# A change to a kernel

A Trainium2 kernel in raw Bass. Each change is traced through the code before it is run; then its result is given, and at the end why.

## The inputs

From the reference program:

~~~python
D_MODEL = 1024
BATCH = 1
SEQ = 256
DEPTH = 1
MEM_LEN = 256
HEAD_DIM = 64
LRU_WIDTH = D_MODEL // 2
LRU_BLOCKS = 8
LRU_BLOCK_W = LRU_WIDTH // LRU_BLOCKS
CONV_W = 4
LRU_C = 8.0
MOBA_HEADS = 4
MOBA_WIDTH = MOBA_HEADS * HEAD_DIM
MOBA_BLOCK = 256
MOBA_TOPK = 3
Q_CHUNK = 128
MEM_HEADS = 4
MEM_WIDTH = MEM_HEADS * HEAD_DIM
MIX_WIDTH = LRU_WIDTH + MOBA_WIDTH + MEM_WIDTH
IN_WIDTH = 2 * LRU_WIDTH + 3 * MOBA_WIDTH + MEM_WIDTH
D_FF = ((8 * D_MODEL // 3 + 127) // 128) * 128
NORM_EPS = 1e-6
DEPTH_2 = 2
CHUNK = 64
Q_BLOCK = 128
EPS = 1e-6
MAX_OFFSET = 4096
HG_HEADS = 4
HG_DK = 128
HG_DV = 128
HG_WIDTH = HG_HEADS * HG_DV
MLA_HEADS = 8
MLA_NOPE = 64
MLA_ROPE = 32
MLA_V = 64
MLA_Q_LORA = 384
MLA_KV_LORA = 256
MLA_DQK = MLA_NOPE + MLA_ROPE
MLA_WIDTH = MLA_HEADS * MLA_V
ROPE_BASE = 10000.0
N_EXPERTS = 16
N_GROUPS = 4
EXPERTS_PER_GROUP = N_EXPERTS // N_GROUPS
TOPK_GROUPS = 1
TOP_K = 2
D_EXPERT = 512
IN_COLS = int(sum(IN_SIZES))
_drawn_inputs = setup_inputs
def setup_inputs(seed=0):
    out = dict(first_inputs(seed))
    for name, value in second_inputs(seed + 1).items():
        if name != "x":
            out[name + "_2"] = value
    return out
def setup_inputs(seed=0):
    import zlib
    import numpy as np
    out = dict(_drawn_inputs(seed))
    spreads = {}
    factors = {'ffn1_norm': 3.167,
     'mix_norm': 4.784,
     'mem_norm': 8.0,
     'lru_a_b': 27.211,
     'lru_x_b': 21.348,
     'moba_q_norm': 6.528,
     'moba_k_norm': 4.124,
     'mem_q_norm': 5.165,
     'mem_k_norm': 8.0,
     'ffn2_norm': 3.191,
     'norm1_g_2': 4.068,
     'hg_lb_logits_2': 4.631,
     'hg_norm_g_2': 29.069,
     'q_norm_g_2': 21.704,
     'kv_norm_g_2': 19.268,
     'final_g_2': 8.724,
     'lru_conv_b': 3.359,
     'norm2_g_2': 8.0,
     'router_bias_2': 8.0}
    for name, (base, spread) in spreads.items():
        noise = np.random.default_rng([zlib.crc32(name.encode()), seed]).standard_normal(out[name].shape)
        drawn = base * np.exp(spread * noise) if base else spread * noise
        out[name] = __import__('jax').numpy.asarray(drawn.astype(out[name].dtype))
    for name, factor in factors.items():
        out[name] = (out[name] * factor).astype(out[name].dtype)
    return out
~~~

## The kernel

This version passes the check below. Parts that the changes do not touch are left out, as marked.

~~~python
from contextlib import ExitStack
import numpy as np
import concourse.bass as bass
from concourse import mybir
F32 = mybir.dt.float32
F32R = mybir.dt.float32r
I32 = mybir.dt.int32
U8 = mybir.dt.uint8
ALU = mybir.AluOpType
ACT = mybir.ActivationFunctionType
AX = mybir.AxisListType
P = 128
SEQ = 256
T = SEQ // P
D = 1024
KC = D // P
EPS = 1e-6
HD = 64
# ... lines 19 to 22 left out
LAYERS = 2
HGH, DK = 4, 128
QL, KVL, ROPE, NOPE, MV = 384, 256, 32, 64, 64
MH = 8
DQK = NOPE + ROPE
NE, NG, EPG, DE = 16, 4, 4, 512
CHUNK = 64
FB = 256
# ... lines 31 to 38 left out
ADA_EACH = (1, 3)
# ... lines 40 to 50 left out
def build(nc, a):
    ctx = ExitStack()
    with ctx:
# ... lines 54 to 57 left out
        bank = [ctx.enter_context(nc.psum_tensor(f"bank{i}", [P, 512], F32)) for i in range(8)]
        x = sb("x", [P, T, D])
        hT_at = nc.sbuf_base
        hT = sb("hT", [P, KC, SEQ])
        xn = sb("xn", [P, T, D])
        ring_at = nc.sbuf_base
        ring = sb("ring", [P, RING, TILE])
        small_a = sb("small_a", [P, 2, 512])
        small_b_at = nc.sbuf_base
        small_b = sb("small_b", [P, 2, 512])
        gbc = sb("gbc", [P, D])
        ident = sb("ident", [P, P])
# ... lines 70 to 72 left out
        modc = sb("modc", [P, LAYERS, 48])
# ... lines 74 to 76 left out
        stat = sb("stat", [P, 8, 32])
# ... lines 78 to 82 left out
        mla_mask = sb("mla_mask", [P, T, SEQ])
# ... lines 84 to 94 left out
        def view(at, *shape):
            n = int(np.prod(shape))
            assert at + n <= ARENA, (at, shape)
            v = arena[:, at:at + n]
            if len(shape) == 2:
                v = v.rearrange("p (a b) -> p a b", b=shape[1])
            if len(shape) == 3:
                v = v.rearrange("p (a b c) -> p a b c", b=shape[1], c=shape[2])
            if len(shape) == 4:
                v = v.rearrange("p (a b c d) -> p a b c d", b=shape[1], c=shape[2], d=shape[3])
            return v
# ... lines 106 to 117 left out
        hT_lo_l = rounded("hT_lo_l", 25152, KC, SEQ)
# ... lines 119 to 144 left out
        G = view(0, T, 2, D)
        hq = view(4096, HGH, SEQ)
        hk = view(5120, HGH, SEQ)
        hg = view(6144, HGH, SEQ)
        hf = view(7168, HGH, SEQ)
        cum = view(8192, HGH * SEQ)
# ... lines 151 to 167 stand in the diff
        oa_sq = view(9216, 1024)
        h_full = tuple(z[:, :, :].rearrange("p a b -> p (a b)").rearrange("p (k s) -> p k s", k=4) for z in (small_a, small_b))
        scr = small_b[:, :, :].rearrange("p a b -> p (a b)")
        hgate = xn[:, 0, :].rearrange("p (h s) -> p h s", h=HGH)
        vh = xn[:, 1, :].rearrange("p (t c) -> p t c", t=T)
        cb = view(0, NE, SEQ)
        sel = view(4096, NE, P)
        ep = view(6144, HGH * SEQ)
# ... lines 176 to 188 left out
        before = view(24096, P)
# ... lines 190 to 198 left out
        acc = bank[0:4]
        two = [b[:, :].rearrange("p (a c) -> p a c", a=2) for b in bank]
        rows, row_loads = {}, []
        def param(tile, name, ap, n):
            at = sum(v[2] for v in rows.values() if v[0] == tile)
# ... lines 204 to 229 left out
        def col(name, i=0, n=1):
            tile, at, _ = rows[name]
            return pcol[:, tile, at + i:at + i + n]
        stream, place, total = [], {}, 0
        def tile(name, src):
            nonlocal total
            stream.append((name, src))
            place[name] = total
            total += 1
# ... lines 239 to 250 left out
        def rws(w, r0, n):
            return w[bass.ds(r0, n * P), :].rearrange("(k p) n -> p k n", p=P)
# ... lines 253 to 272 left out
        for l in range(LAYERS):
# ... lines 274 to 276 left out
            for n in range(3):
                tile(f"misc{n}.{l}", cols(w2, 2048 + MISC_AT[n], FB))
            for n in range(2):
                tile(f"q_up{n}.{l}", cols(a["w_q_up_2"][l], n * QL, QL))
            tile(f"kv_up.{l}", cols(a["w_kv_up_2"][l], 0, 1024))
            for n in range(8):
                tile(f"gates{n}.{l}", cols(w2, 2048 + MISC + n * FB, FB))
# ... lines 284 to 292 stand in the diff
            expert_tiles(f"moe.{l}", by_expert(a["w_gate_2"][l]), by_expert(a["w_up_2"][l]), by_expert(a["w_down_2"][l]))
        class Signals(dict):
            def __missing__(self, name):
                self[name] = sem(name)
                return self[name]
# ... lines 298 to 337 left out
        def _(sp):
            sp.dma_start(x[:, :, :], a["x"][0].rearrange("(t p) d -> p t d", p=P)).then_inc(s["x_in"], 16)
            sp.wait_ge(s["zeroed"], 1)
            for tile_, at, n, ap in row_loads[1::3]:
                sp.dma_start(prow[at:at + n, tile_, :], ap).then_inc(s["rows_in_hw"], 16)
# ... lines 343 to 346 left out
            def load(pos, src, i=0):
# ... lines 348 to 351 left out
                sp.dma_start(dst, src).then_inc(ring_full[pos % RING], 16)
# ... lines 353 to 390 left out
            sp.dma_start(a["out"][0].rearrange("(t p) d -> p t d", p=P), xn[:, :, :]).then_inc(s["out_stored"], 16)
            sp.wait_ge(s["out_stored"], 16)
        @block.gpsimd
        def _(pool):
            done = [0]
            def link(ins):
                done[0] += 1
                ins.then_inc(s["pool_chain"], 1)
                pool.wait_ge(s["pool_chain"], done[0])
            pool.wait_ge(s["zeroed"], 1)
            for tile_, at, n, ap in row_loads[2::3]:
                pool.dma_start(prow[at:at + n, tile_, :], ap).then_inc(s["rows_in"], 16)
# ... lines 403 to 405 left out
            pool.affine_select(out=ident[:, :], in_=ident[:, :], compare_op=ALU.not_equal, fill=1.0,
                               base=0, pattern=[[-1, P]], channel_multiplier=1).then_inc(s["ident"], 1)
# ... lines 408 to 448 left out
        def _(act):
            A = act.activation
            def used(name):
                act.wait_ge(tiles_used, place[name] + 1)
# ... lines 453 to 467 left out
            def turn(run, dst, scale, bias):
                for k in range(KC // 2):
                    if k % 2 == 0:
                        act.wait_ge(s["xnT"], 4 * (run - 1) + k // 2 + 1)
                    src = bank[4 + k // 2][:, (k % 2) * SEQ:(k % 2 + 1) * SEQ]
# ... lines 473 to 553 left out
            def sparse(l):
                pos0 = place[f"moe.{l}"]
                def hi(q, i=0):
                    at = pos0 + q
# ... lines 558 to 638 left out
            def softmax_exp(event, run, src, dst, rows_, scale):
                act.wait_ge(s[event], run)
                for r in rows_:
                    ins = A(dst[:, r, :], src(r), ACT.Exp, bias=stat[:, 4, r:r + 1], scale=scale,
                            accum_out=stat[:, 5, r:r + 1])
# ... lines 644 to 687 left out
            A(v2[:, 0], two[2], ACT.Copy).then_inc(s["v_out"], 1)
# ... lines 689 to 705 left out
            for r in range(8):
                keys = SEQ if r % 2 else P
                ins = A(att_p[:, r, 0:keys], att_p[:, r, 0:keys], ACT.Exp, bias=stat[:, 4, r:r + 1], scale=HD ** -0.5,
                        accum_out=stat[:, 5, r:r + 1])
            ins.then_inc(s["att_exp"], 1)
            act.wait_ge(s["att_max"], 2)
            for r in range(8, 16):
                h, t = (r - 8) // 2, r % 2
                ins = A(att_p[:, r, :], S_BANK[1][2 * t + h % 2][:, (h // 2) * SEQ:(h // 2 + 1) * SEQ], ACT.Exp,
                        bias=stat[:, 4, r:r + 1], scale=HD ** -0.5, accum_out=stat[:, 5, r:r + 1])
# ... lines 716 to 723 left out
            A(mixT[:, 6:8, :], PT_BANK[1][0][:, :].rearrange("p (a c) -> p a c", a=2), ACT.Copy).then_inc(s["mix_heads"], 1)
            act.wait_ge(s["lru_m2"], 1)
            A(lt[:, :, :], lt[:, :, :], ACT.Sqrt, scale=2.0).then_inc(s["lru_mult"], 1)
            used(f"ada{ADA_SLABS - 1}.0")
            A(ada_rows, bank[0][:, :], ACT.Copy).then_inc(s["ada_rows"], 1)
# ... lines 729 to 731 left out
            for l in range(LAYERS):
# ... lines 733 to 746 left out
                ins.then_inc(s["hq"], 1)
# ... lines 748 to 775 left out
                for t in range(T):
                    for half in range(2):
                        src = bank[2 * t + half][:, :].rearrange("p (h c) -> p h c", h=4)
# ... lines 779 to 782 left out
                for n, L in enumerate(LEVELS):
# ... lines 784 to 786 left out
                    ins.then_inc(s["gates"], 1)
                    act.wait_ge(s["scans"], 8 * l + n + 1)
                    if n:
                        act.wait_ge(s["hy"], 8 * l + n)
                    m = HGH * SEQ // (2 * L)
                    dst = hf[:, :, :].rearrange("p h s -> p (h s)").rearrange("p (m two c) -> p m two c", two=2, c=L)
                    span = spans[n % 2].rearrange("p (m two c) -> p m two c", two=2, c=L)
                    after = cum.rearrange("p (m two c) -> p m two c", two=2, c=L) if L == CHUNK else span
                    A(dst[:, :, 1, :], after[:, :, 1, :], ACT.Exp)
# ... lines 796 to 825 stand in the diff
                turn(6 + 2 * l, hT, lambda k: scol[:, l, 1, k:k + 1], lambda k: modc[:, l, 24 + k:25 + k])
                A(xn_parts[0][:, :, :], xn[:, :, :], ACT.Copy).then_inc(s["xn_hi"], 1)
                act.wait_ge(s["logits"], run)
                A(rt[:, 0, :], bank[0][:, 0:T * NE], ACT.Sigmoid).then_inc(s["scores"], 1)
                act.wait_ge(s["fits"], run)
                fits_ = act.value_load(fits[0:1, 0:1], min_val=0, max_val=1)
# ... lines 832 to 840 left out
        def _(pe):
            mm, tr = pe.matmul, pe.transpose
# ... lines 843 to 845 left out
            def turn(run, rows_=xn):
                pe.wait_ge(s["xn"], 2 * run)
# ... lines 848 to 873 left out
            def by_token(name, out, x_lo):
                w = mix_parts(name)
                h_parts = (hT_hi, x_lo)
                for t in range(T):
                    for k in range(KC):
                        for m, (hp, wp) in enumerate(PARTS):
                            ins = mm(out[:, t * FB:(t + 1) * FB], h_parts[hp][:, k, t * P:(t + 1) * P], w[wp][:, k, :],
                                     start=k == 0 and m == 0, stop=k == KC - 1 and m == 2)
                ins.then_inc(tiles_used, 1)
# ... lines 883 to 891 left out
            def rows_product(pos, lhs, out, start, stop, i=0):
                landed(pos, i)
                w = slot_view(pos, 1024)
                for kk in range(2):
                    for t in range(T):
                        for half in range(2):
                            ins = mm(out[2 * t + half][:, :], lhs[:, kk, t * P:(t + 1) * P],
                                     w[:, kk, half * 512:(half + 1) * 512],
                                     start=start and kk == 0, stop=stop and kk == 1)
                ins.then_inc(tiles_used, 1)
            def every_token(l):
                pos0 = place[f"moe.{l}"]
                def rows(kind, e, out, kh, i=0):
                    at = pos0 + tile_of(kind, e)
# ... lines 906 to 1085 left out
            def ada(l, m, out):
                pos = place[f"ada{m}.{l}"]
                landed(pos)
                w = slot_view(pos, FB)
                row, half = m // 2, m % 2
                for k in range(KC):
                    g = 32 * (k % 4)
                    ins = mm(out[g:g + 32, half * FB:(half + 1) * FB], cpick[:, 12 + 32 * k - row:44 + 32 * k - row], w[:, k, :],
                             start=m == 0 and k < 4, stop=m >= ADA_SLABS - 2 and k >= 4, skip_group_check=True)
                ins.then_inc(tiles_used, 1)
            def ada_turn(l, out):
                pe.wait_ge(s["ada_rows"], l + 1)
                pe.wait_ge(s["small_in"], 1)
                for q in range(4):
                    ins = mm(out[:, 12 * q:12 * q + 12], ada_rows[:, q * P:(q + 1) * P], group_sum[:, :], start=True, stop=True)
                ins.then_inc(s["ada_turned"], 1)
# ... lines 1102 to 1173 left out
            for att in range(2):
                for t in range(T):
                    keys = P if att == 0 and t == 0 else SEQ
# ... lines 1177 to 1221 left out
            pe.wait_ge(s["mod"], 1)
            ffn("ffn2", n1, n1, 2)
            pe.wait_ge(s["x"], 6)
            for l in range(LAYERS):
# ... lines 1226 to 1235 left out
                pe.wait_ge(s["hq"], run)
# ... lines 1237 to 1249 left out
                for n in range(2):
# ... lines 1251 to 1253 left out
                    for t in range(T):
                        for k in range(3):
                            ins = mm(bank[4 + 2 * n + t][:, 0:QL], cT[:, k, t * P:(t + 1) * P], w[:, k, :],
                                     start=k == 0, stop=k == 2)
                    ins.then_inc(tiles_used, 1)
                pos = place[f"kv_up.{l}"]
# ... lines 1260 to 1358 stand in the diff
                for n in range(4):
                    rows_product(place[f"w_out{n}.{l}"], hT[:, 2 * n:2 * n + 2, :], acc, n == 0, n == 3)
                turn(6 + 2 * l)
                have_hT(6 + 2 * l)
                gate_rows(2 * l + 2)
# ... lines 1364 to 1400 left out
        def _(v):
            done = [0]
            def link(ins):
                done[0] += 1
                ins.then_inc(s["dve_chain"], 1)
                v.wait_ge(s["dve_chain"], done[0])
            ts, tt, stt, cp = v.tensor_scalar, v.tensor_tensor, v.scalar_tensor_tensor, v.tensor_copy
            M, AD = ALU.mult, ALU.add
            def used(name):
                v.wait_ge(tiles_used, place[name] + 1)
            roots = [0]
            def inverse_root(n, width, event=None):
                roots[0] += 1
                ts(stat[:, 1, 0:n], stat[:, 0, 0:n], 1.0 / width, EPS, M, AD).then_inc(s["ms"], 1)
# ... lines 1415 to 1420 left out
                if event:
                    ins.then_inc(s[event], 1)
                    v.wait_ge(s[event], squares[0])
# ... lines 1424 to 1426 left out
            def normalise_x():
# ... lines 1428 to 1431 left out
                ts(xn[:, 0, :], x[:, 0, :], stat[:, 3, 0:1], None, M).then_inc(s["xn"], 1)
# ... lines 1433 to 1441 left out
            def turn(run, dst, scale, bias):
                for k in range(KC // 2, KC):
                    if k % 2 == 0:
                        v.wait_ge(s["xnT"], 4 * (run - 1) + k // 2 + 1)
                    src = bank[4 + k // 2][:, (k % 2) * SEQ:(k % 2 + 1) * SEQ]
# ... lines 1447 to 1501 left out
            def ffn(name, n, base):
# ... lines 1503 to 1510 left out
                def product(i, c):
# ... lines 1512 to 1514 left out
                    tt(small_a[:, p, :], small_a[:, p, :], bank[5 + 2 * p][:, :], M).then_inc(s["product"], 1)
                def hidden(i, c):
                    p = c % 2
                    v.wait_ge(s["hid_hi"], 2 * i + (base + c + 1))
                    tt(hid_lo[:, p, :], small_a[:, p, :], hid_hi[:, p, :].bitcast(F32), ALU.subtract).then_inc(s["hidden"], 1)
# ... lines 1520 to 1537 left out
            def sparse(l):
# ... lines 1539 to 1552 left out
                def weights(e, i=0):
                    v.wait_ge(s["w_psum"], i + (NE * l + e + 1))
                    cp(w_slot, bank[4][:, 0:1]).then_inc(s["w_slot"], 1)
                def product(e, i=0):
# ... lines 1557 to 1559 left out
                    stt(hid, small_a[:, 0, :], w_slot, bank[5][:, :], M, M).then_inc(s["m_prod"], 1)
# ... lines 1561 to 1597 left out
                cp(sel_r[0:NE, :, :], ident[0:NE, 0:NE].unsqueeze(2).broadcast_to([NE, NE, P])).then_inc(s["posT"], 1)
                lo(3)
                v.wait_ge(s["pos_turned"], l + 1)
                cp(posT[0:NE, :], bank[0][0:NE, 0:SEQ]).then_inc(s["posT"], 1)
# ... lines 1602 to 1617 left out
            def add_gated_to_x():
                for t in range(T):
                    for half in range(2):
                        ins = tt(xn[:, t, half * 512:(half + 1) * 512], acc[2 * t + half][:, :],
                                 gbc[:, half * 512:(half + 1) * 512], M)
                    link(ins)
                    tt(x[:, t, :], x[:, t, :], xn[:, t, :], AD).then_inc(s["x"], 1)
# ... lines 1625 to 1631 stand in the diff
                v.wait_ge(s["mod"], l + 1)
            def gate_diag(l, c0):
                tt(diag[:, :, :], ident[:, :].unsqueeze(1).broadcast_to([P, KC, P]),
                   modc[:, l, c0:c0 + KC].unsqueeze(2).broadcast_to([P, KC, P]), M).then_inc(s["diag"], 1)
            def gate_copy(run, scale):
# ... lines 1637 to 1640 left out
            def negative_max(src, r0, n, scale):
                link(v.tensor_reduce(stat[:, 7, r0:r0 + n], src, AX.X, ALU.max))
                return ts(stat[:, 4, r0:r0 + n], stat[:, 7, r0:r0 + n], -scale, None, M)
# ... lines 1644 to 1651 left out
            normalise(memx, memn).then_inc(s["xn"], 2)
            v.wait_ge(s["prowT"], 1)
            cp(pcol[:, :, :].rearrange("p a b -> p (a b)"), bank[0][:, 0:2 * P])
            cp(abcol[:, :, :].rearrange("p a b -> p (a b)"), bank[1][:, 0:LAYERS * 48]).then_inc(s["pcol"], 1)
# ... lines 1656 to 1664 left out
            cp(qk4[:, 3, :], bank[1][:, :]).then_inc(s["qk_in"], 1)
# ... lines 1666 to 1670 left out
            tt(group_sum[:, :], group_sum[:, :], ident[:, 96:108], AD).then_inc(s["small_in"], 1)
# ... lines 1672 to 1719 left out
            cp(qk4[:, 2, :], bank[3][:, :]).then_inc(s["qk_in"], 1)
# ... lines 1721 to 1726 left out
            tt(rows_.rearrange("p (r c) -> p r c", c=HD), qk_flat.rearrange("p (r c) -> p r c", c=HD),
               stat[:, 3, 0:32].unsqueeze(2).broadcast_to([P, 32, HD]), M).then_inc(s["qkn"], 1)
# ... lines 1729 to 1732 left out
            for t in range(T):
                v.wait_ge(s["att_s"], t + 1)
                keys = SEQ if t else P
# ... lines 1736 to 1755 left out
            for att in range(2):
                v.wait_ge(s["att_exp"], att + 1)
                link(v.reciprocal(stat[:, 6, 8 * att:8 * att + 8], stat[:, 5, 8 * att:8 * att + 8]))
                for r in range(8 * att, 8 * att + 8):
                    keys = SEQ if r % 2 or att else P
# ... lines 1761 to 1791 left out
            scale = DK ** -0.5
            def before_layers():
# ... lines 1794 to 1812 left out
                cp(stat[:, 6, 0:1], stat[:, 7, 0:1]).then_inc(s["small_in"], 1)
                v.wait_ge(s["patterns"], 2)
                v.wait_ge(s["ident"], 1)
# ... lines 1816 to 1826 left out
            for l in range(LAYERS):
# ... lines 1828 to 1842 left out
                ts(hk[:, :, :], hf[:, :, :], -1.0, 1.0, M, AD).then_inc(s["hk"], 1)
# ... lines 1844 to 1877 left out
                ins.then_inc(s["rope"], 1)
                v.wait_ge(s["rope"], 2 * run - 1)
# ... lines 1880 to 1897 left out
                ins.then_inc(s["rope"], 1)
                v.wait_ge(s["hg"], run)
                v.wait_ge(s["hq"], run)
                g_flat = hg[:, :, :].rearrange("p h s -> p (h s)")
                def span(n, L):
# ... lines 1903 to 1911 left out
                    else:
                        src = cum.rearrange("p (h k c) -> p h k c", k=4, c=CHUNK)
# ... lines 1914 to 1918 left out
                        tt(dst[:, :, 3, :], src[:, :, 3, :], wide(end(2)), AD)
                        tt(dst[:, :, 1, :], src[:, :, 1, :], wide(end(1)), ALU.subtract)
                        link(tt(both, end(0), end(1), AD))
                        ins = tt(dst[:, :, 0, :], src[:, :, 0, :], wide(both), ALU.subtract)
                    ins.then_inc(s["scans"], 1)
                def add_level(n, mask):
                    v.wait_ge(s["level"], 9 * l + n + 1)
# ... lines 1926 to 1932 stand in the diff
                            ins = v.copy_predicated(attT[:, t], here, src)
                    ins.then_inc(s["level_added"], 1)
                    v.wait_ge(s["level_added"], 9 * l + n + 1)
                link(v.tensor_tensor_scan(cum, chunk_seg[:, :], g_flat, 0.0, M, AD))
                span(0, LEVELS[0])
                split(tiles[12])
                for n, L in enumerate(LEVELS):
                    if n + 1 < len(LEVELS):
                        span(n + 1, LEVELS[n + 1])
                    if n:
                        v.wait_ge(s["level"], 9 * l + n + 1)
# ... lines 1944 to 1947 left out
                    by = lambda z: z.rearrange("p (m two c) -> p m two c", two=2, c=L)
                    dec = by(hf[:, :, :].rearrange("p h s -> p (h s)"))
                    y = by(hy[:, :])
                    tt(y[:, :, 1, :], dec[:, :, 1, :], by(hq[:, :, :].rearrange("p h s -> p (h s)"))[:, :, 1, :], M)
                    tt(y[:, :, 0, :], dec[:, :, 0, :], by(hk[:, :, :].rearrange("p h s -> p (h s)"))[:, :, 0, :], M)\
# ... lines 1953 to 1964 stand in the diff
                link(v.tensor_reduce(stat[:, 0, 0:8], sq.rearrange("p (r c) -> p r c", c=P), AX.X, AD))
                inverse_root(8, DK)
                tt(oa_flat.rearrange("p (r c) -> p r c", c=P), oa_flat.rearrange("p (r c) -> p r c", c=P),
# ... lines 1968 to 2016 stand in the diff
                used(f"w_out3.{l}")
                v.wait_ge(s["gbc"], 2 * l + 1)
                add_gated_to_x()
                v.wait_ge(s["x"], 8 + 4 * l)
                normalise_x()
                gate_diag(l, 40)
                turn(6 + 2 * l, hT, lambda k: scol[:, l, 1, k:k + 1], lambda k: modc[:, l, 24 + k:25 + k])
                gate_copy(2 * l + 2, 1.0)
                v.wait_ge(s["scores"], run)
# ... lines 2026 to 2061 left out
                tt(r(15), r(13), mx.unsqueeze(2).broadcast_to([P, T, NE]), M).then_inc(s["combine"], 1)
# ... lines 2063 to 2081 left out
                cp(offs, off_f[:, 1, :]).then_inc(s["routed"], 1)
# ... lines 2083 to 2087 left out
                with v.Else():
                    cp(sel[0:NE, :, :], ident[0:NE, 0:NE].unsqueeze(2).broadcast_to([NE, NE, P]))
                    v.wait_ge(s[f"full_pe.{l}"], 1)
                    cp(combT[:, :], bank[2][0:NE, 0:SEQ]).then_inc(s[f"full_dve.{l}"], 1)
# ... lines 2092 to 2106 left out
            v.wait_ge(s["xn"], 18)
            v.wait_ge(s["final_in"], 16)
            tt(xn[:, :, :], xn[:, :, :], fin.unsqueeze(1).broadcast_to([P, T, D]), M).then_inc(s["out_ready"], 1)
# ... lines 2110 to 2127 left out
~~~

## The check

Each version is built for the chip and then run in the instruction-level simulator with its race detector on. The run must end, and the outputs must be finite and agree with the reference within bounds. A version can fail by a data race, a semaphore race, a deadlock, NaN or inf, wrong values, a read of memory that it has not written, or a refusal by the build. The simulator fills memory that was never written with NaN and refuses most reads of bytes that still belong to an earlier tile.

## Change 1, to the kernel above

~~~diff
--- before.py
+++ after.py
@@ -151,17 +151,20 @@
         spans = (view(9216, HGH * SEQ), view(12800, HGH * SEQ))
         hy = view(10240, HGH * SEQ)
         attT = view(11264, 3, HGH, P)
-        mlp_p = view(4096, 16, SEQ)
-        mlp_pT = view(8192, 8, T, SEQ)
+        p_first = view(19008, MH, P)
+        p_second = view(16960, MH, SEQ)
+        pT_first = small_a[:, :, :].rearrange("p a (h c) -> p (a h) c", c=P)
+        pT_second = view(14336, MH, T, P)
         oaT = view(13312, HGH, SEQ)
         misc = view(14336, T, MISC)
         cT = view(15680, 5, SEQ)
         q96 = view(16960, T, MH, DQK)
         k96 = view(18496, T, MH, DQK)
         vm = view(20032, T, MH, MV)
-        qT96 = view(21056, MH, SEQ)
-        kT96 = view(23104, MH, SEQ)
-        ymT = view(14336, 4, SEQ)
+        qT96 = view(14336, MH, SEQ)
+        kT96 = tuple(z[:, :, :].rearrange("p a (h c) -> p (a h) c", c=SEQ) for z in (small_a, small_b))
+        ymT = small_b[:, :, :].rearrange("p a (h c) -> p (a h) c", c=SEQ)
+        T_BANK, P_BANK = bank[6:8], (bank[0], bank[2])
         merged = view(16960, T, D)
         diag = view(19008, KC, P)
         oa = view(8192, T, 512)
@@ -284,9 +287,9 @@
                 if l == 0:
                     ada_tiles(1, ADA_EACH[1] * n, ADA_EACH[1])
             for n in range(2):
+                tile(f"br_b{n}.{l}", rws(a["w_br_b_2"][l], n * FB, 2))
+            for n in range(2):
                 tile(f"br_a{n}.{l}", rws(a["w_br_a_2"][l], n * FB, 2))
-            for n in range(2):
-                tile(f"br_b{n}.{l}", rws(a["w_br_b_2"][l], n * FB, 2))
             for n in range(4):
                 tile(f"w_out{n}.{l}", rws(a["w_out_2"][l], n * FB, 2))
             by_expert = lambda w: w.rearrange("e (k p) n -> p e k n", p=P)
@@ -796,30 +799,44 @@
                     A(dst[:, :, 0, :], span[:, :, 0, :], ACT.Exp, scale=-1.0).then_inc(s["decay"], 1)
                     if n < 6:
                         split(tiles[13 + n])
+                    if n < 2:
+                        act.wait_ge(s["mla_qT"], 2 * l + n + 1)
+                        for b in range(2):
+                            ins = A(qT96[0:DQK, 4 * n + 2 * b:4 * n + 2 * b + 2, :],
+                                    T_BANK[b][0:DQK, :].rearrange("p (h c) -> p h c", h=2), ACT.Copy)
+                        ins.then_inc(s["qT_out"], 1)
+                    elif n < 4:
+                        act.wait_ge(s["mla_kT"], 2 * l + n - 1)
+                        for b in range(2):
+                            ins = A(kT96[n - 2][0:DQK, 2 * b:2 * b + 2, :],
+                                    T_BANK[b][0:DQK, :].rearrange("p (h c) -> p h c", h=2), ACT.Copy)
+                        ins.then_inc(s["kT_out"], 1)
+                    elif n < 7:
+                        act.wait_ge(s["mla_max"], 3 * l + n - 3)
+                        for h in (range(MH), range(4), range(4, MH))[n - 4]:
+                            p_, r = (p_first, h) if n == 4 else (p_second, MH + h)
+                            ins = A(p_[:, h, :], p_[:, h, :], ACT.Exp, bias=stat[:, 4, r:r + 1],
+                                    scale=DQK ** -0.5, accum_out=stat[:, 5, r:r + 1])
+                        ins.then_inc(s["mla_exp"], 1)
+                act.wait_ge(s["mla_pT"], 3 * l + 1)
+                for b in range(2):
+                    ins = A(pT_first[:, 4 * b:4 * b + 4, :], T_BANK[b][:, :].rearrange("p (h c) -> p h c", h=4), ACT.Copy)
+                ins.then_inc(s["pT_act"], 1)
                 if l == 0:
                     used(f"ada{ADA_SLABS - 1}.1")
                     A(ada_rows, bank[3][:, :], ACT.Copy).then_inc(s["ada_rows"], 1)
+                act.wait_ge(s["mla_pT"], 3 * l + 2)
+                for b in range(2):
+                    ins = A(pT_second[:, 2 * b:2 * b + 2], P_BANK[b][:, :].rearrange("p (h a c) -> p h a c", h=2, a=T), ACT.Copy)
+                ins.then_inc(s["pT_act"], 1)
                 root(next(roots))
-                act.wait_ge(s["mla_qT"], run)
-                for n in range(4):
-                    ins = A(qT96[0:DQK, 2 * n:2 * n + 2, :], two[n][0:DQK], ACT.Copy)
-                ins.then_inc(s["qT_out"], 1)
-                for t in range(T):
-                    act.wait_ge(s["mla_max"], T * l + t + 1)
-                    for r in range(8 * t, 8 * t + 8):
-                        ins = A(mlp_p[:, r, :], mlp_p[:, r, :], ACT.Exp, bias=stat[:, 4, r:r + 1],
-                                scale=DQK ** -0.5, accum_out=stat[:, 5, r:r + 1])
-                    ins.then_inc(s["mla_exp"], 1)
-                act.wait_ge(s["mla_pT"], run)
-                for h in range(4):
-                    ins = A(mlp_pT[:, h], two[h], ACT.Copy)
-                ins.then_inc(s["pT_act"], 1)
                 act.wait_ge(s["mla_pv"], run)
                 for n in range(2):
                     ins = A(ymT[:, 2 * n:2 * n + 2, :], two[n], ACT.Copy)
                 ins.then_inc(s["ymT"], 1)
-                act.wait_ge(s["mergedT"], run)
                 for k in range(KC // 2):
+                    if k % 2 == 0:
+                        act.wait_ge(s["mergedT"], 4 * l + k // 2 + 1)
                     ins = A(hT[:, k, :], bank[4 + k // 2][:, (k % 2) * SEQ:(k % 2 + 1) * SEQ], ACT.Copy)
                 ins.then_inc(s["mT_act"], 1)
                 norm(next(roots), "x", 7 + 4 * l)
@@ -1260,99 +1277,120 @@
                 rows_product(pos, cT[:, 3:5, :], bank[0:4], True, True)
                 pe.wait_ge(s["cT_out"], 2 * run)
                 pe.wait_ge(s["rope"], 2 * run)
-                for n in range(9):
-                    if n < 8:
-                        if n >= 3:
-                            pe.wait_ge(s["gates"], 8 * l + n - 2)
-                        by_token(f"gates{n}.{l}", bank[n % 3], hT_lo_l)
-                        if l == 0:
-                            for m in range(ADA_EACH[1] * n, ADA_EACH[1] * (n + 1)):
-                                ada(1, m, bank[3])
+                def mla_turn(half, src, event):
+                    for h in range(4 * half, 4 * half + 4):
+                        for t in range(T):
+                            ins = tr(T_BANK[h % 4 // 2][0:DQK, (h % 2) * SEQ + t * P:(h % 2) * SEQ + (t + 1) * P],
+                                     src[:, t, h, :], ident[:, :])
+                    ins.then_inc(s[event], 1)
+                def mla_scores(part):
+                    for h in (range(MH), range(4), range(4, MH))[part]:
+                        t, keys = (1, SEQ) if part else (0, P)
+                        at = (h % 4 if part else h) * keys
+                        ins = mm(T_BANK[at // 512][:, at % 512:at % 512 + keys], qT96[0:DQK, h, t * P:(t + 1) * P],
+                                 kT96[h // 4][0:DQK, h % 4, 0:keys], start=True, stop=True)
+                    ins.then_inc(s["mla_s"], 1)
+                def second_pT(half, out):
+                    for n in range(8):
+                        ins = tr(out[n // 4][:, (n % 4) * P:(n % 4 + 1) * P],
+                                 p_second[:, 4 * half + n // 2, (n % 2) * P:(n % 2 + 1) * P], ident[:, :])
+                    ins.then_inc(s["mla_pT"], 1)
+                def mla(n):
+                    if n < 2:
+                        if n:
+                            pe.wait_ge(s["qT_out"], 2 * l + 1)
+                        mla_turn(n, q96, "mla_qT")
+                    elif n < 4:
+                        if n == 2:
+                            pe.wait_ge(s["qT_out"], 2 * l + 2)
+                        else:
+                            pe.wait_ge(s["kT_out"], 2 * l + 1)
+                        mla_turn(n - 2, k96, "mla_kT")
+                    elif n < 7:
+                        if n == 4:
+                            pe.wait_ge(s["kT_out"], 2 * l + 2)
+                        else:
+                            pe.wait_ge(s["mla_max"], 3 * l + n - 4)
+                        mla_scores(n - 4)
+                    else:
+                        pe.wait_ge(s["mla_max"], 3 * l + 3)
+                        pe.wait_ge(s["mla_p"], 3 * l + 1)
+                        for h in range(MH):
+                            ins = tr(T_BANK[h // 4][:, (h % 4) * P:(h % 4 + 1) * P], p_first[:, h, :], ident[:, :])
+                        ins.then_inc(s["mla_pT"], 1)
+                for n in range(8):
+                    if n >= 3:
+                        pe.wait_ge(s["gates"], 8 * l + n - 2)
+                    by_token(f"gates{n}.{l}", bank[n % 3], hT_lo_l)
+                    if l == 0:
+                        for m in range(ADA_EACH[1] * n, ADA_EACH[1] * (n + 1)):
+                            ada(1, m, bank[3])
                     if n == 0:
                         pe.wait_ge(s["hk"], run)
                         pe.wait_ge(s["hq"], run)
-                        for t in range(T):
-                            for h in range(HGH):
-                                ins = mm(bank[4 + t][:, h * P:(h + 1) * P], hk[:, h, t * P:(t + 1) * P],
-                                         hq[:, h, t * P:(t + 1) * P], start=True, stop=True)
-                        ins.then_inc(s["level"], 1)
-                        continue
-                    pe.wait_ge(s["hy"], 8 * l + n)
-                    y = hy[:, :].rearrange("p (h s) -> p h s", h=HGH)
-                    if n < 8:
-                        if n >= 2:
-                            pe.wait_ge(s["level_added"], 9 * l + n - 1)
-                        for t in range(T):
-                            for h in range(HGH):
-                                ins = mm(bank[4 + 2 * (n % 2) + t][:, h * P:(h + 1) * P], y[:, h, t * P:(t + 1) * P],
-                                         y[:, h, t * P:(t + 1) * P], start=True, stop=True)
+                        left, right = hk, hq
                     else:
-                        pe.wait_ge(s["level_added"], 9 * l + n - 1)
+                        pe.wait_ge(s["hy"], 8 * l + n)
+                        pe.wait_ge(s["level_added"], 9 * l + n)
+                        left = right = hy[:, :].rearrange("p (h s) -> p h s", h=HGH)
+                    for t in range(T):
                         for h in range(HGH):
-                            ins = mm(bank[4][:, h * P:(h + 1) * P], y[:, h, 0:P], y[:, h, P:SEQ], start=True, stop=True)
+                            ins = mm(bank[4 + t][:, h * P:(h + 1) * P], left[:, h, t * P:(t + 1) * P],
+                                     right[:, h, t * P:(t + 1) * P], start=True, stop=True)
                     ins.then_inc(s["level"], 1)
+                    mla(n)
+                pe.wait_ge(s["hy"], 8 * l + 8)
+                pe.wait_ge(s["level_added"], 9 * l + 8)
+                y = hy[:, :].rearrange("p (h s) -> p h s", h=HGH)
+                for h in range(HGH):
+                    ins = mm(bank[4][:, h * P:(h + 1) * P], y[:, h, 0:P], y[:, h, P:SEQ], start=True, stop=True)
+                ins.then_inc(s["level"], 1)
+                pe.wait_ge(s["gates"], 8 * l + 7)
+                pe.wait_ge(s["mla_p"], 3 * l + 2)
+                second_pT(0, P_BANK)
                 pe.wait_ge(s["level_added"], 9 * l + 9)
                 vh_ = vh[:, :, :].rearrange("p t (h c) -> p t h c", h=HGH)
                 for h in range(HGH):
-                    mm(bank[6][:, h * P:(h + 1) * P], attT[:, 0, h, :], vh_[:, 0, h, :], start=True, stop=True)
+                    mm(bank[4][:, h * P:(h + 1) * P], attT[:, 0, h, :], vh_[:, 0, h, :], start=True, stop=True)
                 for h in range(HGH):
-                    mm(bank[7][:, h * P:(h + 1) * P], attT[:, 1, h, :], vh_[:, 1, h, :], start=True, stop=False)
-                    ins = mm(bank[7][:, h * P:(h + 1) * P], attT[:, 2, h, :], vh_[:, 0, h, :], start=False, stop=True)
+                    mm(bank[5][:, h * P:(h + 1) * P], attT[:, 1, h, :], vh_[:, 1, h, :], start=True, stop=False)
+                    ins = mm(bank[5][:, h * P:(h + 1) * P], attT[:, 2, h, :], vh_[:, 0, h, :], start=False, stop=True)
                 ins.then_inc(s["hg_o"], 1)
                 if l == 0:
-                    ada_turn(1, bank[5])
+                    ada_turn(1, bank[3])
+                pe.wait_ge(s["pT_act"], 2 * l + 1)
+                pe.wait_ge(s["mla_p"], 3 * l + 3)
+                second_pT(1, T_BANK)
                 pe.wait_ge(s["gates"], 8 * l + 8)
-                pe.wait_ge(s["rope"], 2 * run - 1)
-                for src, b0, ev in ((q96, 0, "mla_qT"), (k96, 4, "mla_kT")):
-                    if b0:
-                        pe.wait_ge(s["oa_rows"], run)
-                        pe.wait_ge(s["mod"], 2)
-                    for h in range(MH):
-                        for t in range(T):
-                            ins = tr(bank[b0 + h // 2][0:DQK, (h % 2) * SEQ + t * P:(h % 2) * SEQ + (t + 1) * P],
-                                     src[:, t, h, :], ident[:, :])
-                    ins.then_inc(s[ev], 1)
-                pe.wait_ge(s["qT_out"], run)
-                pe.wait_ge(s["kT_out"], run)
+                pe.wait_ge(s["pT_act"], 2 * l + 2)
+                pe.wait_ge(s["pT_dve"], run)
+                for h in range(MH):
+                    o, at = (h % 2) * MV, (h // 2 % 2) * SEQ
+                    out = bank[h // 4][o:o + MV, at:at + SEQ]
+                    mm(out[:, 0:P], vm[:, 0, h, :], pT_first[:, h, :], start=True, stop=True)
+                    for kb in range(T):
+                        ins = mm(out[:, P:SEQ], vm[:, kb, h, :], pT_second[:, h, kb, :], start=kb == 0, stop=kb == T - 1)
+                ins.then_inc(s["mla_pv"], 1)
+                pe.wait_ge(s["ymT"], run)
+                pe.wait_ge(s["mod"], 2)
+                rows_product(place[f"br_b0.{l}"], ymT[:, 0:2, :], acc, True, False)
+                pe.wait_ge(s["oa_rows"], run)
                 for h in range(HGH):
                     for t in range(T):
                         ins = tr(bank[4 + h // 2][:, (h % 2) * SEQ + t * P:(h % 2) * SEQ + (t + 1) * P],
                                  oa[:, t, h * P:(h + 1) * P], ident[:, :])
                 ins.then_inc(s["oaT"], 1)
-                for t in range(T):
-                    if t:
-                        pe.wait_ge(s["mla_max"], T * l + t)
-                    for h in range(MH):
-                        ins = mm(bank[h // 2][:, (h % 2) * SEQ:(h % 2 + 1) * SEQ], qT96[0:DQK, h, t * P:(t + 1) * P],
-                                 kT96[0:DQK, h, :], start=True, stop=True)
-                    ins.then_inc(s["mla_s"], 1)
+                rows_product(place[f"br_b1.{l}"], ymT[:, 2:4, :], acc, False, True)
                 pe.wait_ge(s["oaT_out"], run)
-                pe.wait_ge(s["mla_p"], run)
-                for h in range(MH):
-                    for t in range(T):
-                        for kb in range(T):
-                            ins = tr(bank[h][:, kb * SEQ + t * P:kb * SEQ + (t + 1) * P],
-                                     mlp_p[:, t * 8 + h, kb * P:(kb + 1) * P], ident[:, :])
-                ins.then_inc(s["mla_pT"], 1)
-                pe.wait_ge(s["pT_act"], run)
-                pe.wait_ge(s["pT_dve"], run)
-                for h in range(MH):
-                    for kb in range(T):
-                        o = (h % 2) * MV
-                        ins = mm(bank[h // 4][o:o + MV, (h // 2 % 2) * SEQ:(h // 2 % 2 + 1) * SEQ],
-                                 vm[:, kb, h, :], mlp_pT[:, h, kb, :], start=kb == 0, stop=kb == T - 1)
-                ins.then_inc(s["mla_pv"], 1)
                 for n in range(2):
                     rows_product(place[f"br_a{n}.{l}"], oaT[:, 2 * n:2 * n + 2, :], bank[4:8], n == 0, n == 1)
-                pe.wait_ge(s["ymT"], run)
-                for n in range(2):
-                    rows_product(place[f"br_b{n}.{l}"], ymT[:, 2 * n:2 * n + 2, :], acc, n == 0, n == 1)
-                pe.wait_ge(s["merged"], run)
-                for k in range(KC):
-                    for t in range(T):
+                for t in range(T):
+                    pe.wait_ge(s["merged"], T * l + t + 1)
+                    for k in range(KC):
                         ins = tr(bank[4 + k // 2][:, (k % 2) * SEQ + t * P:(k % 2) * SEQ + (t + 1) * P],
                                  merged[:, t, k * P:(k + 1) * P], ident[:, :])
-                ins.then_inc(s["mergedT"], 1)
+                        if t and k % 2:
+                            ins.then_inc(s["mergedT"], 1)
                 pe.wait_ge(s["mT_act"], run)
                 pe.wait_ge(s["mT_dve"], run)
                 gate_rows(2 * l + 1)
@@ -1625,7 +1663,7 @@
             def modulation(l):
                 v.wait_ge(s["ada_turned"], l + 1)
                 by_chunk = lambda z: z.rearrange("p (r q) -> p q r", q=4)
-                link(tt(by_chunk(modc[:, l, :]), bank[5 if l else 0][:, 0:48].rearrange("p (q r) -> p q r", r=12),
+                link(tt(by_chunk(modc[:, l, :]), bank[3 if l else 0][:, 0:48].rearrange("p (q r) -> p q r", r=12),
                         by_chunk(abcol[:, l, :]), AD))
                 stt(scol[:, l, 0, :], modc[:, l, 8:16], 1.0, col("n1", 8 * l, 8), AD, M)
                 stt(scol[:, l, 1, :], modc[:, l, 32:40], 1.0, col("n2", 8 * l, 8), AD, M).then_inc(s["mod"], 1)
@@ -1926,7 +1964,7 @@
                     m = level_mask[:, mask, :].unsqueeze(1).broadcast_to([P, HGH, P])
                     here = level_mask[:, mask, :].bitcast(I32).unsqueeze(1).broadcast_to([P, HGH, P])
                     for t in range(T):
-                        src = bank[4 + 2 * (n % 2) + t][:, :].rearrange("p (h c) -> p h c", h=HGH)
+                        src = bank[4 + t][:, :].rearrange("p (h c) -> p h c", h=HGH)
                         if n == 0:
                             ins = tt(attT[:, t], src, m, M)
                         else:
@@ -1953,12 +1991,40 @@
                         .then_inc(s["hy"], 1)
                     if n < 6:
                         split(tiles[13 + n])
+                    if 4 <= n < 7:
+                        v.wait_ge(s["mla_s"], 3 * l + n - 3)
+                        if n == 4:
+                            scores, r0 = p_first, 0
+                            for b in range(2):
+                                ins = tt(p_first[:, 4 * b:4 * b + 4, :], T_BANK[b][:, :].rearrange("p (h c) -> p h c", h=4),
+                                         mla_mask[:, 0:1, 0:P].broadcast_to([P, 4, P]), AD)
+                        else:
+                            h0 = 4 * (n - 5)
+                            scores, r0 = p_second[:, h0:h0 + 4, :], MH + h0
+                            for b in range(2):
+                                ins = tt(p_second[:, h0 + 2 * b:h0 + 2 * b + 2, :],
+                                         T_BANK[b][:, :].rearrange("p (h c) -> p h c", h=2),
+                                         mla_mask[:, 1:2, :].broadcast_to([P, 2, SEQ]), AD)
+                        link(ins)
+                        negative_max(scores, r0, MH if n == 4 else 4, DQK ** -0.5).then_inc(s["mla_max"], 1)
+                    if n >= 5:
+                        v.wait_ge(s["mla_exp"], 3 * l + n - 4)
+                        h0, r0, width = ((0, 0, MH), (0, MH, 4), (4, MH + 4, 4))[n - 5]
+                        p_ = p_first if n == 5 else p_second
+                        link(v.reciprocal(stat[:, 6, r0:r0 + width], stat[:, 5, r0:r0 + width]))
+                        for h in range(width):
+                            ins = ts(p_[:, h0 + h, :], p_[:, h0 + h, :], stat[:, 6, r0 + h:r0 + h + 1], None, M)
+                        ins.then_inc(s["mla_p"], 1)
                 v.wait_ge(s["level"], 9 * l + 9)
                 cp(attT[:, 2], bank[4][:, :].rearrange("p (h c) -> p h c", h=HGH)).then_inc(s["level_added"], 1)
                 v.wait_ge(s["hg_o"], run)
                 for t in range(T):
-                    ins = ts(oa[:, t, :], bank[6 + t][:, :], scale, None, M)
+                    ins = ts(oa[:, t, :], bank[4 + t][:, :], scale, None, M)
                 link(ins)
+                v.wait_ge(s["mla_pT"], 3 * l + 3)
+                for b in range(2):
+                    ins = cp(pT_second[:, 4 + 2 * b:6 + 2 * b], T_BANK[b][:, :].rearrange("p (h a c) -> p h a c", h=2, a=T))
+                ins.then_inc(s["pT_dve"], 1)
                 sq = oa_sq[:, :]
                 oa_flat = oa[:, :, :].rearrange("p t c -> p (t c)")
                 link(tt(sq, oa_flat, oa_flat, M))
@@ -1968,49 +2034,30 @@
                    stat[:, 3, 0:8].unsqueeze(2).broadcast_to([P, 8, P]), M).then_inc(s["oa_rows"], 1)
                 if l == 0:
                     modulation(1)
-                v.wait_ge(s["mla_kT"], run)
-                for n in range(4):
-                    ins = cp(kT96[0:DQK, 2 * n:2 * n + 2, :].rearrange("p h s -> p (h s)"), bank[4 + n][0:DQK, :])
-                ins.then_inc(s["kT_out"], 1)
                 v.wait_ge(s["hgate"], run)
                 v.wait_ge(s["oaT"], run)
                 for h in range(HGH):
                     ins = stt(oaT[:, h, :], bank[4 + h // 2][:, (h % 2) * SEQ:(h % 2 + 1) * SEQ], col("hgn", 4 * l + h),
                               hgate[:, h, :], M, M)
                 ins.then_inc(s["oaT_out"], 1)
-                for t in range(T):
-                    v.wait_ge(s["mla_s"], T * l + t + 1)
-                    for n in range(4):
-                        ins = tt(mlp_p[:, 8 * t + 2 * n:8 * t + 2 * n + 2, :],
-                                 bank[n][:, :].rearrange("p (h c) -> p h c", h=2),
-                                 mla_mask[:, t:t + 1, :].broadcast_to([P, 2, SEQ]), AD)
-                    link(ins)
-                    negative_max(mlp_p[:, 8 * t:8 * t + 8, :], 8 * t, 8, DQK ** -0.5).then_inc(s["mla_max"], 1)
-                v.wait_ge(s["mla_exp"], T * (l + 1))
-                link(v.reciprocal(stat[:, 6, 0:16], stat[:, 5, 0:16]))
-                for r in range(16):
-                    ins = ts(mlp_p[:, r, :], mlp_p[:, r, :], stat[:, 6, r:r + 1], None, M)
-                ins.then_inc(s["mla_p"], 1)
-                v.wait_ge(s["mla_pT"], run)
-                for h in range(4, MH):
-                    ins = cp(mlp_pT[:, h].rearrange("p a b -> p (a b)"), bank[h][:, :])
-                ins.then_inc(s["pT_dve"], 1)
-                used(f"br_a1.{l}")
-                for t in range(T):
-                    for half_ in range(2):
-                        c = slice(half_ * 512, half_ * 512 + 512)
-                        ins = stt(merged[:, t, c], G[:, t, 0, c], 1.0, bank[4 + 2 * t + half_][:, :], AD, M)
-                link(ins)
+                v.wait_ge(s["oaT_out"], run)
                 used(f"br_b1.{l}")
                 for t in range(T):
                     for half_ in range(2):
                         c = slice(half_ * 512, half_ * 512 + 512)
                         ins = stt(xn[:, t, c], G[:, t, 1, c], 1.0, acc[2 * t + half_][:, :], AD, M)
                 link(ins)
-                tt(merged[:, :, :], merged[:, :, :], xn[:, :, :], AD).then_inc(s["merged"], 1)
+                used(f"br_a1.{l}")
+                for t in range(T):
+                    for half_ in range(2):
+                        c = slice(half_ * 512, half_ * 512 + 512)
+                        ins = stt(merged[:, t, c], G[:, t, 0, c], 1.0, bank[4 + 2 * t + half_][:, :], AD, M)
+                    link(ins)
+                    tt(merged[:, t, :], merged[:, t, :], xn[:, t, :], AD).then_inc(s["merged"], 1)
                 gate_diag(l, 16)
-                v.wait_ge(s["mergedT"], run)
                 for k in range(KC // 2, KC):
+                    if k % 2 == 0:
+                        v.wait_ge(s["mergedT"], 4 * l + k // 2 + 1)
                     ins = cp(hT[:, k, :], bank[4 + k // 2][:, (k % 2) * SEQ:(k % 2 + 1) * SEQ])
                 ins.then_inc(s["mT_dve"], 1)
                 gate_copy(2 * l + 1, 0.5)
~~~

### Trace

1. Hunks in diff order.
 - Views: `p_first` 19008–20032, `p_second` 16960–19008, `pT_first` on `small_a`, `pT_second` 14336–16384, `qT96` moved to 14336–16384, `kT96` onto `small_a`/`small_b`, `ymT` onto `small_b`; `T_BANK` = banks 6, 7, `P_BANK` = banks 0, 2.
 - Tile stream: `br_b` tiles now precede `br_a`.
 - ACT: MLA copies and exps interleaved in the level loop (`mla_qT`, `qT_out`, `mla_kT`, `kT_out`, `mla_max`, `mla_exp`), then `pT_act` twice; `mergedT` waited per bank.
 - PE: levels on banks 4, 5 only, `mla(n)` per level, new tail, `br_b` before `br_a`, `merged` waited per `t`, `mergedT` incremented four times a layer.
 - `modulation`: bank 5 becomes bank 3 for l=1.
 - DVE `add_level`: source is `bank[4 + t]`.
 - DVE loop: masks, maxima and normalisation at n=4..7; `oa` from banks 4, 5; `pT_dve`.
 - DVE tail: `br_b` summed first, `merged` finished and signalled per `t`.

2. Arena overlaps. `qT96` covers `misc` (14336–15680) and part of `cT` (15680–16960). ACT writes it after `mla_qT`, which follows the `kv_up` matmuls in PE order; PE had also waited `rope` 2*run. `p_second` covers `q96` and the first 512 of `k96`; `p_first` covers the rest of `k96`. DVE writes them after `mla_s`, behind all the transposes of `k96`. `pT_second` covers `qT96`, and is written after `mla_pT` 3l+2, behind `mla_scores(2)`. `pT_first` replaces `kT96[0]` and `ymT` replaces `kT96[1]` behind the same scores. The Trainium skill states that matmuls start and complete in program order, so each later PE signal covers the earlier reads.

3. Is `k96` complete when `mla(2)` reads it, now that the `gates` 8l+8 wait no longer precedes it? `mla(2)` waits `qT_out` 2l+2, which ACT raises in its n=1 trip, behind anything it did with `src = bank[2 * t + half]` before the loop. The DVE part is behind `rope` 2*run. The exact writers are in left-out lines; for whichever of the two engines writes, those waits cover it. ScalarE is strict FIFO by the Trainium skill.

4. Transposes and scores. For half 0, head 3 goes to `T_BANK[1]`, columns 256–511; ACT copies `T_BANK[1]` into `qT96[.., 2:4, :]`, which agrees. Score part 0: head 5 has `at` = 640, bank 7 column 128; DVE reads bank 7 as heads 4..7, which agrees. Parts 1 and 2 put two 256-wide heads in each bank. Statistics rows are 0..7 for `p_first` and 8..15 for `p_second`, identical on ACT (`MH + h`) and DVE (`r0 = MH + h0`).

5. Waiting chain, l=0. ACT n=0 waits `mla_qT` 1, raised in PE trip 0; PE trip 1 waits `qT_out` 1. `mla(2)` waits `qT_out` 2, `mla(3)` waits `kT_out` 1, `mla(4)` waits `kT_out` 2. DVE n=4 raises `mla_max` 1 after `mla_s` 1; ACT n=4 then raises `mla_exp` 1, and DVE n=5 consumes it after raising `mla_max` 2. The last trip: `mla(7)` needs `mla_max` 3 and `mla_p` 1, both already behind DVE n=6. `mla_p` 3 comes from DVE n=7 with `mla_exp` 3 from ACT n=6. No cycle among these lines.

6. Can the new `level_added` wait close a cycle? PE trip n waits 9l+n, so add n-1 must be done, while DVE trip n waits `level` 9l+n+1. The `add_level` calls are in lines left out, before `by =`. Nothing follows the loop except the ninth add, so eight adds fall within the eight trips. Adding level n in trip n satisfies it; where exactly the calls sit is unseen, so this is left without a finding.

7. Tail banks. `second_pT(0)` writes banks 0 and 2 after `gates` 8l+7, which covers gates 6 (bank 0) and 5 (bank 2). `second_pT(1)` rewrites banks 6, 7 after `pT_act` 2l+1. PV writes banks 0, 1 after `gates` 8l+8 and `pT_act` 2l+2. `ada_turn` reuses bank 3 after ACT's `ada_rows` 2, and `mod` 2 precedes the `br_b` write to `acc`. In PV the two query groups share a bank, but each finishes before the next `start`; the Trainium skill says a first matmul clears bits, not data, so finished sums survive.

8. Branch products. Uses are `br_b0`, `br_b1`, `br_a0`, `br_a1`, the new stream order. `br_a` goes to `bank[4:8]` with `out[2 * t + half]`: t=0 in banks 4, 5 and t=1 in banks 6, 7. The `oaT` banks 4, 5 were released by `oaT_out`. `xn` overwrites `hgate`, whose reads finish before `v.wait_ge(s["oaT_out"], run)`.

9. Does the per-`t` `merged` signal release the banks that PE writes? DVE trip t=0 reads banks 4, 5, links, and `tt(merged[:, t, :], ...).then_inc(s["merged"], 1)` brings `merged` to 2l+1. Trip t=1 then issues `stt(merged[:, t, c], G[:, t, 0, c], 1.0, bank[4 + 2 * t + half_][:, :], AD, M)`, reading all 512 columns of banks 6 and 7.
 PE at t=0 waits `merged` T*l+1 = 2l+1 and runs k=0..7 into `bank[4 + k // 2]`. For k=4, t=0 that is bank 6, columns 0–127; k=6 is bank 7, columns 0–127. The only wait before these is 2l+1, which does not include trip t=1. Those columns hold the t=1 `br_a` sums that DVE still has to read.

10. Does another line order this? DVE's `link` in trip t=1 orders DVE only. `used(f"br_a1.{l}")` orders DVE behind PE's product, not PE's transposes behind DVE. PE's next `merged` wait, 2l+2, comes after all eight t=0 transposes. ACT and DVE waits on `mergedT` lie later. Nothing orders the bank 6 and 7 write against the read, on either layer. The Trainium skill also says a TensorE write with a VectorE read of one bank and quadrant at once is a collision with wrong data. The old code raised `merged` once, after both t.

11. Remaining `mergedT` counts: t=1 with odd k increments four times per layer, matching ACT waits 4l+1, 4l+2 and DVE waits 4l+3, 4l+4. `gate_diag` writes 19008–20032 over `p_first`, long since transposed.

12. Weighing. The fault in step 9 is present on every schedule, in layer 0 first: PE transposes for t=0 overwrite banks 6 and 7 that DVE reads for t=1, with no ordering. The unseen `add_level` placement is only a residual deadlock risk. The forecast is a data race on PSUM banks 6 and 7.

Verdict before the run: it fails with a data race (chance of passing: 4 in 100).

### Result

The version failed with a data race.

~~~text
PsumBankConflict: PSUM bank conflict (core 0): PE WRITE(bank6) and the earlier DVE READ(bank6) both use PSUM bank 6, partitions 0-31, and nothing orders them: the earlier instruction is DVE instruction #665 and engine PE is only synchronized with DVE instructions through #664.
Prior Instruction I-9949 : DVE TensorScalarPtr out=[dt.float32@sb_arena_set+17984:[[27200, 128], [1, 512]]] in=[dt.float32@sb_arena_set+2048:[[27200, 128], [1, 512]], 1, dt.float32@bank6_set:[[512, 128], [1, 512]]] op0=AluOpType.add reverse0=False op1=AluOpType.mult reverse1=False apply_transpose=False is_tensor_scalar_addr=False is_scalar_tensor_tensor=True is_tensor_tensor_scan=False negate_second_output=False 
Current Instruction I-5951 :  PE Matmult out=[dt.float32@bank6_set:[[512, 128], [1, 128]]] in=[dt.float32@sb_ident_set:[[128, 128], [1, 128]], dt.float32@sb_arena_set+17472:[[27200, 128], [1, 128]]] start_tensor_calc=True stop_tensor_calc=True is_transpose=True tile_size=(128, 128) tile_position=(0, 0) 
Prior Instruction Traceback:
  File
~~~

## Trying a fix

Step 9 found this. DVE #665 writes 17984, which is 16960 + 1024: `merged` at t=1, reading bank 6. PE reads 17472, which is k=4 at t=0, synchronized through #664 only. PE needs the second `merged` count before k=4; banks 4 and 5 may start earlier.

~~~diff
--- before.py
+++ after.py
@@ -1388,4 +1388,6 @@
                     pe.wait_ge(s["merged"], T * l + t + 1)
                     for k in range(KC):
+                        if t == 0 and k == KC // 2:
+                            pe.wait_ge(s["merged"], T * l + 2)
                         ins = tr(bank[4 + k // 2][:, (k % 2) * SEQ + t * P:(k % 2) * SEQ + (t + 1) * P],
                                  merged[:, t, k * P:(k + 1) * P], ident[:, :])
~~~

The count 2l+2 follows the t=1 reads of banks 6 and 7 and their `link`, so the k=4..7 transposes come after them. The k=0..3 transposes touch only banks 4 and 5, read before 2l+1. DVE raises both counts without waiting for `mergedT`, so no cycle forms, and the `mergedT` counts are unchanged. The remaining risk is a later fault that this one hid, in the rest of the layer or in layer 1. Chance of passing: 86 in 100.

The patched version passed the check.

The pass confirms that ordering the k=4..7 transposes behind `merged` 2l+2 closes the conflict, with no other fault behind it in the check; the patched version was not run on a chip. It is a cure. It gives up the overlap of those four t=0 transposes with DVE's t=1 trip, including its final addition, which reads no PSUM. The k=0..3 transposes may still start at 2l+1.

## Why change 1 failed

The deciding rule is that two engines' accesses to one PSUM bank and quadrant must be ordered; the Trainium skill's PSUM page gives it. Before the change, `merged` was raised once, after the reads for both t, which protected these banks. A chip can be harmed too: that page reports `PSUM_COLLISION` with wrong data, and the code can also overwrite unread sums (not run).

The trace in hindsight. The forecast was right, and step 9 decided it.

One statement of step 6 is too broad. It says "PE trip n waits 9l+n", but the `level_added` wait stands in the `else` of `if n == 0:`, so PE trip 0 has no such wait.

Steps 3 and 6 rest on left-out lines, the writers of `k96` and the place of the `add_level` calls. The patched version keeps those lines and passes, so in the simulator neither doubt is a fault.

To carry over. When one completion signal is split into one per part, check what each consumer released by the first part touches, even if its inputs are ready. Where it touches a PSUM bank and quadrant that a later part still uses from another engine, the two accesses must be ordered, as by the further wait here.
